# A change to a kernel

A Trainium2 kernel in Tile for eight cores. Each change is traced through the code before it is run; then its result is given, and at the end why.

## The inputs

From the reference program:

~~~python
D_MODEL = 2048
BATCH = 1
SEQ = 1024
DEPTH = 1
MEM_LEN = 256
EPS = 1e-6
Q_BLOCK = 128
NEG_BIG = 1e9
MLA_HEADS = 8
MLA_NOPE = 128
MLA_ROPE = 64
MLA_V = 128
MLA_Q_RANK = 512
MLA_KV_RANK = 512
ROPE_THETA = 10000.0
NSA_HEADS = 4
NSA_DK = 192
NSA_DV = 128
CMP_LEN = 32
CMP_STRIDE = 16
SLC_LEN = 64
SLC_TOPN = 16
WIN = 512
MEM_HEADS = 4
MEM_DH = 128
MLA_WIDTH = MLA_HEADS * MLA_V
NSA_WIDTH = NSA_HEADS * NSA_DV
MEM_WIDTH = MEM_HEADS * MEM_DH
MIX_WIDTH = MLA_WIDTH + NSA_WIDTH + MEM_WIDTH
IN_SPLITS = (
    MLA_Q_RANK, MLA_KV_RANK, MLA_ROPE, MLA_WIDTH,
    NSA_HEADS * NSA_DK, NSA_DK, NSA_DV, NSA_DK, NSA_DV,
    NSA_DK, NSA_DV, 3 * NSA_HEADS, NSA_WIDTH,
    MEM_WIDTH, MEM_WIDTH,
)
D_IN = sum(IN_SPLITS)
kernel_name = "hybrid_mla_nsa_memory_block"
_drawn_inputs = setup_float32
def setup_float32(seed: int = 0) -> dict:
    key = jax.random.key(0)
    ks = jax.random.split(key, 20)
    def nrm(k, shape, scale):
        return jax.random.normal(k, shape, jnp.float32) * scale
    def gain(k, shape):
        return 1.0 + 0.01 * jax.random.normal(k, shape, jnp.float32)
    return {
        "x": nrm(ks[0], (BATCH, SEQ, D_MODEL), 1.0),
        "mem": nrm(ks[1], (BATCH, MEM_LEN, D_MODEL), 1.0),
        "norm_g": gain(ks[2], (DEPTH, D_MODEL)),
        "w_in": nrm(ks[3], (DEPTH, D_MODEL, D_IN), D_MODEL ** -0.5),
        "q_norm_g": gain(ks[4], (DEPTH, MLA_Q_RANK)),
        "w_uq": nrm(ks[5], (DEPTH, MLA_Q_RANK, MLA_HEADS * (MLA_NOPE + MLA_ROPE)), MLA_Q_RANK ** -0.5),
        "kv_norm_g": gain(ks[6], (DEPTH, MLA_KV_RANK)),
        "w_ukv": nrm(ks[7], (DEPTH, MLA_KV_RANK, MLA_HEADS * (MLA_NOPE + MLA_V)), MLA_KV_RANK ** -0.5),
        "cmp_pe_k": nrm(ks[8], (DEPTH, CMP_LEN, NSA_DK), 0.02),
        "cmp_pe_v": nrm(ks[9], (DEPTH, CMP_LEN, NSA_DV), 0.02),
        "cmp_w1k": nrm(ks[10], (DEPTH, CMP_LEN * NSA_DK, NSA_DK), (CMP_LEN * NSA_DK) ** -0.5),
        "cmp_w2k": nrm(ks[11], (DEPTH, NSA_DK, NSA_DK), NSA_DK ** -0.5),
        "cmp_w1v": nrm(ks[12], (DEPTH, CMP_LEN * NSA_DV, NSA_DV), (CMP_LEN * NSA_DV) ** -0.5),
        "cmp_w2v": nrm(ks[13], (DEPTH, NSA_DV, NSA_DV), NSA_DV ** -0.5),
        "mem_norm_g": gain(ks[14], (DEPTH, D_MODEL)),
        "w_mem_kv": nrm(ks[15], (DEPTH, D_MODEL, 2 * MEM_WIDTH), D_MODEL ** -0.5),
        "w_out": nrm(ks[16], (DEPTH, MIX_WIDTH, D_MODEL), MIX_WIDTH ** -0.5),
        "final_norm_g": gain(ks[17], (D_MODEL,)),
    }
def setup_float32(seed=0):
    import zlib
    import numpy as np
    out = dict(_drawn_inputs(seed))
    spreads = {}
    factors = {'norm_g': 8.0,
     'q_norm_g': 8.0,
     'kv_norm_g': 8.0,
     'cmp_pe_k': 8.0,
     'cmp_pe_v': 64.0,
     'cmp_w1k': 4.211,
     'cmp_w2k': 4.26,
     'mem_norm_g': 8.0,
     'final_norm_g': 31.896}
    for name, (base, spread) in spreads.items():
        noise = np.random.default_rng([zlib.crc32(name.encode()), seed]).standard_normal(out[name].shape)
        drawn = base * np.exp(spread * noise) if base else spread * noise
        out[name] = __import__('jax').numpy.asarray(drawn.astype(out[name].dtype))
    for name, factor in factors.items():
        out[name] = (out[name] * factor).astype(out[name].dtype)
    return out
def setup_inputs():
    return {k: jnp.asarray(v).astype(jnp.bfloat16) for k, v in setup_float32(0).items()}
~~~

## The kernel

This version passes the check below. Parts that the changes do not touch are left out, as marked.

~~~python
import numpy as np
import ml_dtypes
from contextlib import ExitStack
import concourse.bass as bass
import concourse.tile as tile
from concourse import mybir
from concourse.libnrt import PhysicalAddress, get_dma_mask_from_physical, logical_to_physical_core_id
from concourse.kernels.custom_comms.mesh import (
    tile_mesh_allgather_device,
    tile_mesh_alltoall_device,
)
F32 = mybir.dt.float32
F16 = mybir.dt.float16
BF16 = mybir.dt.bfloat16
ACT = mybir.ActivationFunctionType
ALU = mybir.AluOpType
AX = mybir.AxisListType
NEG = -1e30
GROUPS = [list(range(8))]
ALL = ("core_a", "core_b", "hbm")
OFF_LORA, OFF_KR, OFF_ZMLA, OFF_QN, OFF_KV = 0, 1024, 1088, 2112, 2880
OFF_G, OFF_ZN, OFF_QM, OFF_ZM = 3840, 3852, 4364, 4876
def input_shard_spec():
    return {
        "x": (None, ("core_a", "core_b"), None),
        "mem": (None, ALL, None),
        "w_mem_kv": (None, None, ALL),
        "cmp_w1k": (None, ALL, None),
        "cmp_w1v": (None, ALL, None),
        "cmp_pe_k": (None, ALL, None),
        "cmp_pe_v": (None, ALL, None),
        "w_uq": (None, None, ALL),
        "w_ukv": (None, None, ALL),
    }
def _tables():
    i = np.arange(128)[:, None]
    msk = np.zeros((2, 128, 1024), np.float32)
    vld = np.zeros((2, 128, 4), np.float32)
    for par in range(2):
# ... lines 40 to 44 left out
        for j in range(4):
            t = 2 * j * 128 + tt
            n = np.arange(128)[None]
            msk[par, :, 512 + 128 * j : 640 + 128 * j] = np.where((16 * n + 31 <= t) & (n < 63), 0, NEG)
            vld[par, :, j] = (t[:, 0] >= 31).astype(np.float32)
    dmask = np.where(np.arange(128)[None] <= i, 0, NEG)
    sl = 2.0 ** (-8.0 * np.arange(1, 5) / 4)
    ali = np.zeros((4, 1152), np.float32)
    for h in range(4):
        ali[h, :1024] = sl[h] * np.arange(1024)
        ali[h, 1024:1087] = sl[h] * (np.arange(63) * 16 + 15.5)
    pos = np.arange(1024, dtype=np.float32)
    inv = 10000.0 ** (-np.arange(0, 64, 2, dtype=np.float32) / 64)
# ... lines 58 to 61 left out
    return dict(
        msk=msk.astype(bf), vld=vld, dmask=dmask.astype(bf), ali=ali.astype(np.float16),
        cs=cs.astype(np.float16), id16=np.eye(128, dtype=np.float16), idbf=np.eye(128).astype(bf),
    )
ARRIVAL = (1, 2, 4, 5, 6, 3, 7)
def gather_to_rank0(tc, every, mine, stream, groups):
    sem_of = {r: i for i, g in enumerate(groups) for r in g}
    with tc.collective(replica_groups=GROUPS, shared_outs=[every[:]], sems=len(groups), stream=stream) as cc:
        for arm in tc.SwitchCoreId([mybir.EngineType.Pool], n=256):
            node, base = arm.node_id_4, arm.logical - arm.logical % 8
            phys = [logical_to_physical_core_id(base + r, node, trn_type="TRN2") for r in range(8)]
            me = arm.pa.phys
            if arm.logical == base:
                cc.wait_entry_barrier(synchronizes=[every[:]])
                for i, g in enumerate(groups):
                    inc = sum(bin(get_dma_mask_from_physical(phys[r], me)).count("1") for r in g)
                    cc.wait_inc(cc.sems[i], inc, acquire=[every[:, r - 1, :] for r in g])
            else:
                r = arm.logical - base
                pa = PhysicalAddress.from_phys(phys[0], node_id=node)
                cc.remote_dma(
                    every[:, r - 1, :], mine, remote_sem=cc.sems[sem_of[r]], pid=pa.pnc,
                    routing_id=pa.rid, dma_engine_mask=get_dma_mask_from_physical(me, phys[0]),
                )
def kernel(tc, ins, outs):
    ET = mybir.EngineType
    with tc.manual_schedule(engines={ET.PE, ET.DVE, ET.Activation, ET.SP}):
        _body(tc, ins, outs)
def _body(tc, ins, outs):
    nc = tc.nc
    out = outs[0]
    PE, DVE, SC, PL, SP = nc.tensor, nc.vector, nc.scalar, nc.gpsimd, nc.sync
    T = {k: nc.inline_tensor(v, name=f"tab_{k}") for k, v in _tables().items()}
    pid = nc.partition_id()
    par = pid % 2
    hd = pid // 2
    wv = ins["w_in"][0].rearrange("(p k) c -> p k c", k=16)
    NS = 192.0 ** -0.5
    es = ExitStack()
    with es:
        cst = es.enter_context(tc.tile_pool(name="cst", bufs=1))
        wk = es.enter_context(tc.tile_pool(name="wk", bufs=2))
        psA = es.enter_context(tc.tile_pool(name="psA", bufs=2, space=bass.MemoryType.PSUM))
        psT = es.enter_context(tc.tile_pool(name="psT", bufs=2, space=bass.MemoryType.PSUM))
        psC = es.enter_context(tc.tile_pool(name="psC", bufs=2, space=bass.MemoryType.PSUM))
        def A():
            return psA.tile([128, 1024], F32, name="A", tag="A")
        def TF():
            return psT.tile([128, 512], F32, name="T", tag="T")
        def CT():
            flip[0] ^= 1
            return TF() if flip[0] else C()
        flip = [0]
        def TT():
            return TF()[:].bitcast(F16)
        def C():
            return psC.tile([128, 512], F32, name="C", tag="C")
        mhalf = cst.tile([128, 16], F32, name="mhalf")
        PL.memset(mhalf[:], -0.5)
        st1c = tc.tile_pool(name="st1", bufs=1, side="right")
        s1 = st1c.__enter__()
        atc = tc.tile_pool(name="at", bufs=1)
        at = atc.__enter__()
        e0c = tc.tile_pool(name="e0", bufs=1)
        e0 = e0c.__enter__()
        xs = e0.tile([128, 2048], BF16, name="xs")
        for h in range(2):
            SP.dma_start(xs[:, h * 1024 : h * 1024 + 1024], ins["x"][0, bass.ds(par * 128, 128), h * 1024 : h * 1024 + 1024])
        id16 = cst.tile([128, 128], F16, name="id16")
        SC.dma_start(id16[:], T["id16"][:])
        gx = cst.tile([128, 16], BF16, name="gx")
        SC.dma_start(gx[:], ins["norm_g"][0].rearrange("(p k) -> p k", k=16))
        gm = cst.tile([128, 16], BF16, name="gm")
        SC.dma_start(gm[:], ins["mem_norm_g"][0].rearrange("(p k) -> p k", k=16))
        xT = s1.tile([128, 4, 8, 16, 32], F16, name="xT")
        memT = s1.tile([128, 8, 16, 32], F16, name="memT")
        xts = e0.tile([128, 4, 16, 32], F16, name="xts")
        mts = s1.tile([128, 16, 32], F16, name="mts")
        mt0 = e0.tile([128, 16, 32], F16, name="mt0")
        ms = e0.tile([32, 2048], BF16, name="ms")
        wA = e0.tile([128, 16, 128], BF16, name="wA")
        wB = e0.tile([128, 16, 128], BF16, name="wB")
        wC = s1.tile([128, 16, 128], BF16, name="wC")
        wD = s1.tile([128, 16, 256], BF16, name="wD")
        wE = s1.tile([128, 16, 128], BF16, name="wE")
        wF = s1.tile([128, 16, 128], BF16, name="wF")
        wG = s1.tile([128, 16, 128], BF16, name="wG")
        wmk = s1.tile([128, 16, 128], BF16, name="wmk")
        is67 = (pid + 2) // 8
        is7 = (pid + 1) // 8
        oa = hd * 320 + par * 192 - is67 * 512 - is7 * 512 + OFF_KV
        ob = hd * 320 + par * 192 - is67 * 256 - is7 * (512 + 2304) + (OFF_KV + 64)
        oa = nc.s_assert_within(oa, 0, 5324)
        ob = nc.s_assert_within(ob, 0, 5324)
        SP.dma_start(ms[:], ins["mem"][0])
        SP.dma_start(wB[:, :, 0:64], wv[:, :, bass.ds(oa, 64)])
        SP.dma_start(wB[:, :, 64:128], wv[:, :, bass.ds(ob, 64)])
        def after(i, on):
            tc.add_manual_dep(
                i.ins, on.ins.name,
                mybir.DependencyInfo(mybir.DependencyClass.Sync, mybir.DependencyReason.DATA),
                reason="keeps the transfer this starts behind the exchange queued before it",
            )
        def load(dst, src, on):
            after(SP.dma_start(dst, src), on)
        def rstd_diag(src, p, nm):
            j1 = e0.tile([128, 1024], BF16, name="j1", tag="j1", bufs=1)
            j2 = e0.tile([128, 1024], BF16, name="j2", tag="j2", bufs=1)
            sa = cst.tile([128, 1], F32, name=f"sa{nm}")
            sb = cst.tile([128, 1], F32, name=f"sb{nm}")
            DVE.scalar_tensor_tensor(j2[0:p, :], src[:, 0:1024], 1.0, src[:, 0:1024], ALU.mult, ALU.mult, accum_out=sb[0:p, :])
            SC.activation(j1[0:p, :], src[:, 1024:2048], ACT.Square, accum_out=sa[0:p, :])
            DVE.tensor_scalar(sa[0:p, :], sa[0:p, :], sb[0:p, :], 2048e-6, ALU.add, ALU.add)
            r = cst.tile([128, 1], F32, name=f"r{nm}")
            PL.tensor_tensor(r[0:p, :], sa[0:p, :], mhalf[0:p, 0:1], ALU.pow)
            dg = cst.tile([128, 128], F16, name=f"dg{nm}")
            DVE.tensor_scalar(dg[0:p, 0:p], id16[0:p, 0:p], r[0:p, :], 2048.0 ** 0.5, ALU.mult, ALU.mult)
            return dg
        gxf = cst.tile([128, 16], F32, name="gxf")
        gmf = cst.tile([128, 16], F32, name="gmf")
# ... lines 182 to 187 left out
        def ev_dve(q, k0, k1):
            DVE.tensor_tensor(
                xts[:, :, 4 * q + k0 : 4 * q + k1, :],
                px[q][:, k0 * 128 : k1 * 128].rearrange("p (k c i) -> p c k i", c=4, i=32),
                gxf[:, 4 * q + k0 : 4 * q + k1].unsqueeze(1).unsqueeze(3).to_broadcast([128, 4, k1 - k0, 32]),
                ALU.mult,
            )
        def ev_act(q, k):
            SC.activation(xts[:, :, 4 * q + k, :], px[q][:, k * 128 : k * 128 + 128].rearrange("p (c i) -> p c i", c=4), ACT.Copy, scale=gxf[:, 4 * q + k : 4 * q + k + 1])
# ... lines 197 to 200 left out
        ev_dve(3, 0, 4)
        with tc.collective(replica_groups=GROUPS, shared_outs=[xT[:]], sems=4, stream="x") as cc:
            incs = [
                cc.remote_dma_broadcast_einops(
                    xT[:, c].rearrange("p r k i -> p r (k i)"), xts[:, c].rearrange("p k i -> p (k i)"),
                    remote_sem=cc.sems[c], repeat="R p f -> S p R f",
                )
                for c in range(4)
            ]
            for c in range(4):
                cc.wait_inc(cc.sems[c], incs[c], acquire=[xT[:, c]])
        dgm = rstd_diag(ms[:], 32, "m")
        DVE.tensor_copy(gmf[:], gm[:])
        msv = ms[:].rearrange("p (d k) -> p d k", k=16)
        cmm = C()
        for k in range(16):
            i = PE.matmul(cmm[:, k * 32 : k * 32 + 32], msv[:, :, k], dgm[0:32, 0:32], start=True, stop=True)
            if k == 0:
                load(wA[:], wv[:, :, bass.ds(pid * 128 + OFF_LORA, 128)], i)
        DVE.tensor_copy(mt0[:].rearrange("p k i -> p (k i)"), cmm[:])
        warm = TF()
        for k in range(18):
            PE.matmul(warm[:, 0:256], wB[:, 0, :], xs[:, 0:256], start=True, stop=True)
        w1kA = at.tile([128, 4, 192], BF16, name="w1kA")
        w1kB = at.tile([128, 2, 192], BF16, name="w1kB")
        w1v = at.tile([128, 4, 128], BF16, name="w1v")
        w1k = ins["cmp_w1k"][0].rearrange("(l d) c -> d l c", d=192)
        peA = at.tile([128, 4], BF16, name="peA")
        peB = at.tile([128, 2], BF16, name="peB")
        peV = at.tile([128, 4], BF16, name="peV")
        pk = ins["cmp_pe_k"][0].rearrange("l d -> d l")
        w2k0 = at.tile([128, 192], BF16, name="w2k0")
        w2k1 = at.tile([128, 192], BF16, name="w2k1")
        w2v = at.tile([128, 128], BF16, name="w2v")
        PL.memset(w2k1[0:64, :], 0.0)
        msk = at.tile([128, 1024], BF16, name="msk")
        vld = at.tile([128, 4], F32, name="vld")
        dmask = at.tile([128, 128], BF16, name="dmask")
        idbf = at.tile([128, 128], BF16, name="idbf")
        cs = at.tile([128, 1024], F16, name="cs")
        ali = T["ali"]
        ksB = at.tile([65, 1024], F16, name="ksB")
        kwB = at.tile([65, 1024], F16, name="kwB")
        kcmB = at.tile([65, 128], F16, name="kcmB")
        wuq_r = at.tile([128, 4, 192], BF16, name="wuq_r")
        wukv_r = at.tile([128, 4, 256], BF16, name="wukv_r")
        gqk = at.tile([128, 8], BF16, name="gqk")
        q1n = at.tile([128, 512], F16, name="q1n")
        q2n = at.tile([65, 512], F16, name="q2n")
        g4 = at.tile([128, 512], F16, name="g4")
        qm = at.tile([128, 512], F16, name="qm")
        SC.dma_start(idbf[:], T["idbf"][:])
        SC.dma_start(dmask[:], T["dmask"][:])
        SC.dma_start(vld[:], T["vld"][:].rearrange("a p c -> p a c")[:, bass.ds(par, 1), :].rearrange("p a c -> p (a c)"))
        SC.dma_start(peA[:], pk[0:128])
        SC.dma_start(peB[0:64], pk[128:192, 0:2])
        SC.dma_start(peB[64:128], pk[128:192, 2:4])
        SC.dma_start(peV[:], ins["cmp_pe_v"][0].rearrange("l d -> d l"))
        SC.dma_start(ksB[64:65, :], ali[bass.ds(hd, 1), 0:1024])
        SC.dma_start(kwB[64:65, :], ali[bass.ds(hd, 1), 0:1024])
        SC.dma_start(kcmB[64:65, :], ali[bass.ds(hd, 1), 1024:1152])
        def loads_a(on):
            load(gqk[:, 0:4], ins["q_norm_g"][0].rearrange("(k p) -> p k", p=128), on)
            load(gqk[:, 4:8], ins["kv_norm_g"][0].rearrange("(k p) -> p k", p=128), on)
            load(wuq_r[:], ins["w_uq"][0].rearrange("(k p) c -> p k c", p=128), on)
            load(wukv_r[:], ins["w_ukv"][0].rearrange("(k p) c -> p k c", p=128), on)
            load(msk[:], T["msk"][:].rearrange("a p c -> p a c")[:, bass.ds(par, 1), :].rearrange("p a c -> p (a c)"), on)
            load(cs[:], T["cs"][:], on)
        def loads_b(on):
            load(wF[:], wv[:, :, bass.ds(hd * 128 + OFF_QM, 128)], on)
            load(wmk[:], ins["w_mem_kv"][0].rearrange("(p k) c -> p k c", k=16), on)
            load(wE[:], wv[:, :, bass.ds(hd * 128 + OFF_ZN, 128)], on)
            load(wG[:], wv[:, :, bass.ds(hd * 128 + OFF_ZM, 128)], on)
            load(w1kA[:], w1k[0:128], on)
            load(w1kB[0:64], w1k[128:192, 0:2, :], on)
            load(w1kB[64:128], w1k[128:192, 2:4, :], on)
            load(w1v[:], ins["cmp_w1v"][0].rearrange("(l d) c -> d l c", d=128), on)
            load(w2k0[:], ins["cmp_w2k"][0, 0:128, :], on)
            load(w2k1[64:128, :], ins["cmp_w2k"][0, 128:192, :], on)
            load(w2v[:], ins["cmp_w2v"][0], on)
        PL.memset(wD[:, :, 192:256], 0.0)
        PL.memset(q2n[64:65, :], 1.0)
        gqkf = at.tile([128, 8], F32, name="gqkf")
        wuq = at.tile([128, 4, 256], F16, name="wuq")
        wukv = at.tile([128, 4, 256], F16, name="wukv")
        def f_wmla():
            DVE.tensor_copy(gqkf[:], gqk[:])
            for k in range(4):
                g = gqkf[:, k : k + 1]
                DVE.tensor_scalar(wuq[:, k, 0:192], wuq_r[:, k, :], g, NS, ALU.mult, ALU.mult)
                DVE.tensor_scalar(wuq[:, k, 192:224], wuq_r[:, k, 160:192], g, NS, ALU.mult, ALU.mult)
                DVE.tensor_scalar(wuq[:, k, 224:256], wuq_r[:, k, 128:160], g, NS, ALU.mult, ALU.mult)
                SC.activation(wukv[:, k, :], wukv_r[:, k, :], ACT.Copy, scale=gqkf[:, 4 + k : 5 + k])
        k2 = at.tile([65, 1024], F16, name="k2")
        PL.memset(k2[64:65, :], 0.0)
        krt = at.tile([128, 1024], F16, name="krt")
        def f_kr():
            DVE.tensor_copy(krt[0:64, :], kv_all[64:128, 7, :])
            DVE.tensor_copy(krt[64:96, :], kv_all[96:128, 7, :])
            DVE.tensor_copy(krt[96:128, :], kv_all[64:96, 7, :])
            t1 = wk.tile([128, 1024], F16, name="pt", tag="pt", bufs=3)[0:64, :]
            t2 = wk.tile([128, 1024], F16, name="pt", tag="pt", bufs=3)[0:64, :]
            DVE.tensor_tensor(t1, krt[0:64, :], cs[0:64, :], ALU.mult)
            DVE.tensor_tensor(t2, krt[64:128, :], cs[64:128, :], ALU.mult)
            DVE.tensor_tensor(k2[0:64, :], t1, t2, ALU.add)
        lora = e0.tile([128, 1024], F16, name="lora")
        ssq_s = cst.tile([128, 8], F32, name="ssq_s")
        kvs = e0.tile([128, 1024], F16, name="kvs")
        sq = e0.tile([128, 1024], BF16, name="sq", tag="sq", bufs=1)
        ones = cst.tile([128, 1], BF16, name="ones")
        PL.memset(ones[:], 1.0)
        def nat(t, c):
            return t[:, 0:1024].rearrange("p (r c i) -> p r c i", c=2, i=64)[:, :, c, :]
# ... lines 314 to 326 left out
        def nat(t, c):
            return t[:, 0:1024].rearrange("p (r c q i) -> p c r q i", c=2, q=2, i=32)[:, c]
        def psv(c):
            return c[:].rearrange("p (q r i) -> p r q i", q=2, i=32)
# ... lines 331 to 337 left out
        kv_all = cst.tile([128, 8, 1024], F16, name="kv_all")
# ... lines 339 to 347 left out
        kcB = at.tile([128, 1040], F16, name="kcB")
# ... lines 349 to 353 left out
        def add_pe(src, pe, n, nm):
            t = at.tile([128, n, 64], F16, name=f"cp{nm}")
            DVE.tensor_tensor(
                t[:, :, 0:63],
                src.rearrange("p (n l) -> p l n", l=16)[:, 0:n, :],
                pe.unsqueeze(2).to_broadcast([128, n, 63]),
                ALU.add,
            )
            return t
# ... lines 363 to 368 left out
        lora_all = cst.tile([128, 8, 1024], F16, name="lora_all")
        ssq_all = cst.tile([128, 8, 8], F32, name="ssq_all")
        with tc.collective(replica_groups=GROUPS, shared_outs=[lora_all[:], ssq_all[:]], sems=2, stream="lo") as cc:
            i0 = cc.remote_dma_broadcast_einops(lora_all[:], lora[:], remote_sem=cc.sems[0], repeat="R p f -> S p R f")
            i1 = cc.remote_dma_broadcast_einops(ssq_all[:], ssq_s[:], remote_sem=cc.sems[1], repeat="R p f -> S p R f")
            cc.wait_inc(cc.sems[0], i0, acquire=[lora_all[:]])
            cc.wait_inc(cc.sems[1], i1, acquire=[ssq_all[:]])
        c, t5 = proj(wD[:, :, 128:256], par)
        loads_a(t5)
# ... lines 378 to 383 left out
        at2c = tc.tile_pool(name="at2", bufs=1, reuse_waits="tile")
        at2 = at2c.__enter__()
        kmv_all = at2.tile([128, 8, 256], F16, name="kmv_all")
        vm = at.tile([128, 2, 128], F16, name="vm")
        def v_nat(src, nm):
            t = TT()
            for b in range(8):
                PE.transpose(t[:, b * 128 : (b + 1) * 128], src[:, b * 128 : (b + 1) * 128], id16[:])
            v = at2.tile([128, 8, 128], F16, name=nm)
            DVE.tensor_copy(v[:].rearrange("p a b -> p (a b)"), t[:])
            return v
        km = kmv_all[:, bass.ds(hd, 1), :].rearrange("p a f -> p (a f)")
        def mem_v():
            t = TT()
            for b in range(2):
                PE.transpose(t[:, b * 128 : (b + 1) * 128], kmv_all[:, bass.ds(hd + 4, 1), b * 128 : (b + 1) * 128].rearrange("p a f -> p (a f)"), id16[:])
            SC.copy(vm[:].rearrange("p a b -> p (a b)"), t[:, 0:256])
        gate = at.tile([128, 4, 3], F32, name="gate")
        def gates():
            gt = TT()
            for j in range(4):
                PE.transpose(gt[:, j * 128 : (j + 1) * 128], g4[:, j * 128 : (j + 1) * 128], id16[:])
            gview = gt[:, 0:512].rearrange("p (j c) -> p j c", c=128)[:, :, 64:67]
            SC.activation(gate[:], gview, ACT.Tanh, scale=0.5)
            DVE.tensor_scalar(gate[:], gate[:], 0.5, 0.5, ALU.mult, ALU.add)
            DVE.tensor_tensor(gate[:, :, 0:1], gate[:, :, 0:1], vld[:].unsqueeze(2), ALU.mult)
        vs = v_nat(kv_all[:, 3, :], "vs")
        vw = v_nat(kv_all[:, 5, :], "vw")
        def mem_proj():
            c, _ = proj(wF, par)
            SC.activation(qm[:], c[:], ACT.Copy, scale=128.0 ** -0.5)
            c = C()
            for k in range(16):
                PE.matmul(c[:, 0:256], wmk[:, k, :], memT[:, :, k, :], start=(k == 0), stop=(k == 15))
            kmv = cst.tile([128, 256], F16, name="kmv")
            SC.copy(kmv[:], c[:, 0:256])
            tile_mesh_allgather_device(tc, kmv_all[:], kmv[:], "R p f -> S p R f", replica_groups=GROUPS, stream="me")
        hp = at.tile([128, 192], F16, name="hp")
        hp_all = at.tile([128, 8, 192], F16, name="hp_all")
        PL.memset(hp[:], 0.0)
        cp = {}
        def compression_in():
            cp["A"] = add_pe(kvf[:, bass.ds(pid * 4, 1008)], peA[:], 4, "A")
            cp["B"] = add_pe(kcB[:, bass.ds(pid * 4, 1008)], peB[:], 2, "B")
            cp["V"] = add_pe(kvf[:, bass.ds(pid * 4 + 1024, 1008)], peV[:], 4, "V")
# ... lines 429 to 444 left out
        kcmA = at.tile([128, 128], F16, name="kcmA")
        vcm = at.tile([128, 128], F16, name="vcm")
        hs = at.tile([128, 3, 64], F32, name="hs")
        hk = at.tile([128, 3, 128], F16, name="hk")
        PL.memset(hk[:], 0.0)
        def finish_s():
            t = wk.tile([128, 512], F32, name="th", tag="th")[:, 0:384].rearrange("p (a f) -> p a f", a=2)
            PL.tensor_tensor(t, hp_all[:, 0:2, :], hp_all[:, 2:4, :], ALU.add)
            for r in (4, 6):
                PL.tensor_tensor(t, t, hp_all[:, r : r + 2, :], ALU.add)
            PL.tensor_tensor(hs[:].rearrange("p m n -> p (m n)"), t[:, 0], t[:, 1], ALU.add)
        def finish_a():
            th = at.tile([128, 3, 64], F32, name="hth")
            SC.activation(th[:], hs[:], ACT.Tanh, scale=0.5)
            DVE.scalar_tensor_tensor(hk[:, :, 0:63], th[:, :, 0:63], 1.0, hs[:, :, 0:63], ALU.add, ALU.mult)
        def finish_b():
            c = C()
            PE.matmul(c[:, 0:128], w2k0[:, 0:128], hk[:, 0, :], start=True, stop=False)
            PE.matmul(c[:, 0:128], w2k1[:, 0:128], hk[:, 1, :], start=False, stop=True)
            PE.matmul(c[:, 128:256], w2k0[:, 64:192], hk[:, 0, :], start=True, stop=False)
            PE.matmul(c[:, 128:256], w2k1[:, 64:192], hk[:, 1, :], start=False, stop=True)
            PE.matmul(c[:, 256:384], hk[:, 2, :], w2v[:], start=True, stop=True)
            DVE.tensor_scalar(kcmA[:], c[:, 0:128], 0.5, None, ALU.mult)
            DVE.tensor_scalar(kcmB[0:64, :], c[64:128, 128:256], 0.5, None, ALU.mult)
            DVE.tensor_scalar(vcm[:], c[:, 256:384], 0.5, None, ALU.mult)
        z_mla = cst.tile([128, 1024], F16, name="z_mla")
        u_n = at2.tile([128, 512], F16, name="u_n")
        u_m = at2.tile([128, 512], F16, name="u_m")
        def f_z(w, dst, sel):
            def go():
                ps, _ = proj(w, sel)
                th = wk.tile([128, 512], F32, name="th", tag="th")
                SC.activation(th[:], ps[:], ACT.Tanh, scale=0.5)
                if isinstance(sel, int):
                    for q in range(2):
                        DVE.scalar_tensor_tensor(
                            dst[:].rearrange("p (r c i) -> p c r i", c=4, i=32)[:, 2 * sel + q],
                            th[:, q * 256 : q * 256 + 256].rearrange("p (r i) -> p r i", i=32), 1.0,
                            ps[:, q * 256 : q * 256 + 256].rearrange("p (r i) -> p r i", i=32),
                            ALU.add, ALU.mult,
                        )
                else:
                    DVE.scalar_tensor_tensor(dst[:], th[:], 1.0, ps[:], ALU.add, ALU.mult)
            return go
        q1 = at2.tile([128, 1024], F16, name="q1")
        q2 = at2.tile([65, 1024], F16, name="q2")
        k1 = at2.tile([128, 1024], F16, name="k1")
        v = at2.tile([128, 8, 128], F16, name="v")
        PL.memset(q2[64:65, :], 0.0)
        fr = at.tile([128, 16], F32, name="fr")
        Fb = at2.tile([128, 1024], F16, name="Fb")
        fr16 = at.tile([128, 16], F16, name="fr16")
        fs = at.tile([128, 16], F32, name="fs")
        def f_stats():
            for i in range(2):
                DVE.reduce_sum(fs[:, 8 * i : 8 * i + 8], ssq_all[:, 4 * i : 4 * i + 4, :].rearrange("p r b -> p b r"), axis=AX.X)
            DVE.tensor_scalar(fs[:], fs[:], 1.0 / 512, 1e-6, ALU.mult, ALU.add)
            PL.tensor_tensor(fr[:], fs[:], mhalf[:], ALU.pow)
        def f_F():
            DVE.tensor_copy(fr16[:], fr[:])
            for hf in range(2):
                a = CT()
                for b in range(4):
                    PE.matmul(a[:, b * 128 : (b + 1) * 128], fr16[:, 8 + 4 * hf + b : 9 + 4 * hf + b].to_broadcast([128, 128]), id16[:], start=True, stop=True)
                SC.copy(Fb[:, hf * 512 : hf * 512 + 512], a[:])
        def lin(w, k0, c0, sl):
            c = CT()
            for k in range(4):
                PE.matmul(c[:], w[:, k, c0 : c0 + 128], lora_all[:, k0 + k, sl], start=(k == 0), stop=(k == 3))
            return c
        def f_q1(hf):
            sl = slice(hf * 512, hf * 512 + 512)
            c = lin(wuq, 0, 0, sl)
            SC.copy(q1[:, sl], c[:])
        def f_q2(hf):
            sl = slice(hf * 512, hf * 512 + 512)
            c = lin(wuq, 0, 128, sl)
            t = wk.tile([128, 512], F16, name="q2a", tag="q2a", bufs=1)
            t2 = wk.tile([64, 512], F16, name="q2b", tag="q2b", bufs=1)
            SC.copy(t[:], c[:])
            DVE.tensor_tensor(t2[:], t[64:128, :], cs[64:128, sl], ALU.mult)
            DVE.tensor_tensor(t[0:64, :], t[0:64, :], cs[0:64, sl], ALU.mult)
            DVE.tensor_tensor(q2[0:64, sl], t[0:64, :], t2[:], ALU.add)
        def f_k1(hf):
            sl = slice(hf * 512, hf * 512 + 512)
            c = lin(wukv, 4, 0, sl)
            DVE.tensor_tensor(k1[:, sl], c[:], Fb[:, sl], ALU.mult)
        def f_v(hf):
            c = CT()
            for b in range(4):
                for k in range(4):
                    PE.matmul(c[:, b * 128 : (b + 1) * 128], lora_all[:, 4 + k, hf * 512 + b * 128 : hf * 512 + (b + 1) * 128], wukv[:, k, 128:256], start=(k == 0), stop=(k == 3))
            for b in range(4):
                SC.activation(v[:, hf * 4 + b, :], c[:, b * 128 : (b + 1) * 128], ACT.Copy, scale=fr[:, 8 + hf * 4 + b : 9 + hf * 4 + b])
        o1 = at2.tile([128, 2, 8, 64], F16, name="o1")
        o1d = at2.tile([128, 4, 8, 64], F16, name="o1d")
        o2 = [cst.tile([128, 8, 128], F16, name="o20"), at2.tile([128, 8, 128], F16, name="o21")]
        def spread(t):
            src = o1[:, t].rearrange("p (c q) i -> p q c i", q=2)
            dst = o1d[:, 2 * t : 2 * t + 2].rearrange("p q (c e) i -> p e q c i", e=2)
            for e in range(2):
                DVE.tensor_copy(dst[:, e], src)
        bal = {"d": 0.0, "a": 0.0}
        class Part:
            def __init__(s, pairs, n, masks, gate, vals, tgt, col=0, qs=None):
                s.pairs, s.n, s.masks, s.gate, s.vals, s.tgt, s.col, s.qs = pairs, n, masks, gate, vals, tgt, col, qs
        class Target:
            def __init__(s, nparts, write, cols=1):
                s.left = [nparts] * cols
                s.seen = [False] * cols
                s.write, s.ps = write, None
        class Unit:
            def __init__(s, parts):
                s.parts = parts
            def S(s):
                a = A()
                s.P = wk.tile([128, 1024], F16, name="P", tag="P", bufs=3)
                off = 0
                for p in s.parts:
                    p.off = off
                    off += p.n
                    c0 = p.off
                    while c0 < p.off + p.n:
                        c1 = min(p.off + p.n, (c0 // 512 + 1) * 512)
                        r0, r1 = c0 - p.off, c1 - p.off
                        ms = [(max(m, r0), min(m + mk.shape[1], r1), m, mk) for m, mk in p.masks if m < r1 and m + mk.shape[1] > r0]
                        for i, (lh, rh) in enumerate(p.pairs):
                            PE.matmul(a[:, c0:c1], lh, rh[:, r0:r1], start=(i == 0), stop=(i == len(p.pairs) - 1 and not ms))
                        for i, (b0, b1, m, mk) in enumerate(ms):
                            PE.matmul(a[:, p.off + b0 : p.off + b1], idbf[:], mk[:, b0 - m : b1 - m], start=False, stop=(i == len(ms) - 1))
                        c0 = c1
                s.a = a
            def M(s):
                a = s.a
                np_ = len(s.parts)
                s.sm = wk.tile([128, 4], F32, name="sm", tag="sm", bufs=4)
                m = wk.tile([128, 4], F32, name="m", tag="m", bufs=4)
# ... lines 582 to 595 left out
            def D(s):
                np_ = len(s.parts)
                rc = wk.tile([128, 4], F32, name="rc", tag="rc", bufs=4)
                DVE.tensor_scalar(rc[:, 0:np_], s.sm[:, 0:np_], 1e-20, None, ALU.add)
                DVE.reciprocal(rc[:, 0:np_], rc[:, 0:np_])
                for k, p in enumerate(s.parts):
                    p.dg = wk.tile([128, 128], F16, name="dg", tag="dg", bufs=8)
# ... lines 603 to 608 left out
            def X(s):
                s.pt = wk.tile([128, 1024], F16, name="pt", tag="pt", bufs=3)
# ... lines 611 to 640 left out
        o1a = at2.tile([128, 512], F16, name="o1a")
        def w_sw(j, first):
            def go(ps):
                sl = slice(j * 128, (j + 1) * 128)
                if first:
                    DVE.tensor_copy(o1a[:, sl], ps[:, 0:128])
                else:
                    DVE.tensor_tensor(o1a[:, sl], ps[:, 0:128], o1a[:, sl], ALU.add)
            return go
        def w_cmp(ps):
            t = wk.tile([128, 512], F16, name="oc", tag="oc", bufs=1)
            DVE.tensor_tensor(t[:], ps[:], o1a[:], ALU.add)
            DVE.scalar_tensor_tensor(o1[:, 0].rearrange("p s i -> p (s i)"), t[:], 0.5, u_n[:], ALU.mult, ALU.mult)
            spread(0)
        def w_mem(ps):
            DVE.scalar_tensor_tensor(o1[:, 1].rearrange("p s i -> p (s i)"), ps[:], 0.5, u_m[:], ALU.mult, ALU.mult)
            spread(1)
        def w_o2(b):
            def go(ps):
                DVE.scalar_tensor_tensor(
                    o2[b % 2][:, b - b % 2 : b - b % 2 + 2, :], ps[:, 0:128].unsqueeze(1).to_broadcast([128, 2, 128]), 0.5,
                    z_mla[:, b * 128 : (b + 1) * 128].unsqueeze(1).to_broadcast([128, 2, 128]), ALU.mult, ALU.mult,
                )
            return go
# ... lines 665 to 681 left out
        def mla(b):
            n = (b + 1) * 128
            return Unit([Part([(q1[:, b * 128 : n], k1[:]), (q2[:, b * 128 : n], k2[:])], n, [(n - 128, dmask[:])], None, [v[:, i, :] for i in range(8)], Target(1, w_o2(b)), qs=fr[:, b : b + 1])])
# ... lines 685 to 693 left out
        fill = {i: [] for i in range(len(units) + 3)}
        fill[0] = [lambda: f_q1(0), lambda: f_q2(0)]
        fill[1] = [mem_proj]
        fill[2] = [f_z(wE, u_n, par), compression_in]
        fill[3] = [f_z(wG, u_m, par), partial_compression]
        fill[4] = [mem_v, f_F, lambda: f_q1(1), lambda: f_k1(0), lambda: f_q2(1), finish_s]
        fill[5] = [lambda: f_k1(1), lambda: f_v(0), lambda: f_v(1), finish_a]
        fill[6] = [finish_b]
        CLOSE = 3
        N = len(units)
        r1 = cst.tile([128, 4, 8, 64], F16, name="r1")
        r1v = r1[:].rearrange("p t (h a) i -> p t h (a i)", a=2)
        r2 = {1: cst.tile([128, 8, 128], F16, name="r21")}
        ob = {}
        def open_out():
            wop = es.enter_context(tc.tile_pool(name="wop", bufs=1, side="right"))
            w = ob["w"] = wop.tile([128, 16, 1024], BF16, name="w_out")
            ob["y"] = wop.tile([128, 2, 1024], F32, name="y")
            ob["xr"] = wop.tile([128, 2, 1024], BF16, name="xr")
            ob["gf"] = wop.tile([128, 1024], BF16, name="gf")
            ob["every"] = [wop.tile([128, 7, 1024], BF16, name="every1")]
            ob["yg"] = {1: wop.tile([128, 1024], F32, name="yg1")}
            ob["yo"] = {1: wop.tile([128, 1024], BF16, name="yo1")}
            wov = ins["w_out"][0].rearrange("(k p) c -> p k c", p=128)
            for c4 in list(range(8, 16)) + list(range(8)):
                SP.dma_start(w[:, c4, :], wov[:, c4, bass.ds(par * 1024, 1024)])
                if c4 == 11:
                    SP.dma_start(ob["xr"][:], ins["x"][0].rearrange("(q p) c -> p q c", q=2)[:, :, bass.ds(par * 1024, 1024)])
            SP.dma_start(ob["gf"][:], ins["final_norm_g"][bass.ds(par * 1024, 1024)].partition_broadcast(128))
        def f_out(q, n):
            def go():
                c = CT()
                sl = slice(n * 512, n * 512 + 512)
                for i in range(8):
                    PE.matmul(c[:], r1v[:, 2 * (i // 4) + q, i % 4], ob["w"][:, 8 + i, sl], start=(i == 0), stop=(i == 7))
                DVE.tensor_tensor(ob["y"][:, q, sl], c[:], ob["xr"][:, q, sl], ALU.add)
            return go
        CHUNKS = [[(0, 512), (512, 256), (768, 256)], [(0, 512), (512, 512)]]
        ssy = [cst.tile([128, len(c)], F32, name=f"ssy{q}") for q, c in enumerate(CHUNKS)]
        ssa = [cst.tile([128, 8, len(c)], F32, name=f"ssa{q}") for q, c in enumerate(CHUNKS)]
        def f_mla(q, n):
            def go():
                c = CT()
                c0, w = CHUNKS[q][n]
                sl = slice(c0, c0 + w)
                for h in range(8):
                    PE.matmul(c[:, 0:w], r2[q][:, h, :], ob["w"][:, h, sl], start=(h == 0), stop=(h == 7))
                yy = ob["y"][:, q, sl]
                DVE.tensor_tensor(yy, c[:, 0:w], yy, ALU.add)
                jk = wk.tile([128, 512], BF16, name="jk", tag="jk", bufs=1)
                SC.activation(jk[:, 0:w], yy, ACT.Square, accum_out=ssy[q][:, n : n + 1])
                DVE.tensor_tensor((ob["yg"] if q else ob["yo"])[q][:, sl], yy, ob["gf"][:, sl], ALU.mult)
                if n == len(CHUNKS[q]) - 1:
                    tile_mesh_allgather_device(tc, ssa[q][:], ssy[q][:], "R p f -> S p R f", replica_groups=GROUPS, stream=f"s{q}")
            return go
        def finalize(q, every):
            st = cst.tile([128, 1], F32, name=f"st{q}")
            ry = cst.tile([128, 1], F32, name=f"ry{q}")
            yo = ob["yo"][q]
            DVE.reduce_sum(st[:], ssa[q][:, bass.ds(hd * 2, 2), :].rearrange("p a b -> p (a b)"), axis=AX.X)
            DVE.tensor_scalar(st[:], st[:], 1.0 / 2048, 1e-6, ALU.mult, ALU.add)
            PL.tensor_tensor(ry[:], st[:], mhalf[:, 0:1], ALU.pow)
            DVE.tensor_scalar(yo[:, 0:640], ob["yg"][q][:, 0:640], ry[:], None, ALU.mult)
            SC.activation(yo[:, 640:1024], ob["yg"][q][:, 640:1024], ACT.Copy, scale=ry[:])
            gather_to_rank0(tc, every, yo[:], f"f{q}", [(1, 2), (4, 5, 6), (3, 7)])
        def finalize_at_rank0(every, own):
            gather_to_rank0(tc, every, ob["yo"][0][:], "f0", [(1,), (2, 4), (5, 6), (3, 7)])
            st = cst.tile([128, 4], F32, name="st0")
            ry = cst.tile([128, 4], F32, name="ry0")
            DVE.reduce_sum(st[:], ssa[0][:].rearrange("p (c e) b -> p c (e b)", e=2), axis=AX.X)
            DVE.tensor_scalar(st[:], st[:], 1.0 / 2048, 1e-6, ALU.mult, ALU.add)
            PL.tensor_tensor(ry[:], st[:], mhalf[:, 0:4], ALU.pow)
            DVE.tensor_scalar(own[:], ob["yo"][0][:], ry[:, 0:1], None, ALU.mult)
            for R in ARRIVAL:
                c = R // 2
                DVE.tensor_scalar(every[:, R - 1, :], every[:, R - 1, :], ry[:, c : c + 1], None, ALU.mult)
        fill[13] = [f_out(1, 0)]
        fill[14] = [f_out(1, 1)]
        fill[15] = [f_out(0, 0)]
        fill[16] = [f_mla(1, 0)]
        fill[17] = [f_mla(1, 1)]
        fill[18] = [lambda: finalize(1, ob["every"][0]), f_out(0, 1)]
        for i in range(N + 3):
# ... lines 777 to 782 left out
            if 0 <= i - 1 < N:
                units[i - 1].D()
            if 0 <= i - 3 < N and i > N:
                units[i - 3].V()
            for f in fill.get(i, []):
                f()
            if i == CLOSE:
                st1c.__exit__(None, None, None)
                open_out()
            if 0 <= i - 3 < N and i <= N:
                units[i - 3].V()
            if i - 3 == n_nsa - 1:
                tile_mesh_alltoall_device(tc, r1[:], o1d[:], "R p t S i -> S p t R i", replica_groups=GROUPS, stream="a1")
            if i - 3 == n_nsa + 2:
                tile_mesh_alltoall_device(tc, r2[1][:], o2[1][:], replica_groups=GROUPS, stream="a2")
        o2last = o2[0]
        at2c.__exit__(None, None, None)
        atc.__exit__(None, None, None)
        fin = es.enter_context(tc.tile_pool(name="fin", bufs=1, reuse_waits="tile"))
        r2[0] = fin.tile([128, 8, 128], F16, name="r20")
        tile_mesh_alltoall_device(tc, r2[0][:], o2last[:], replica_groups=GROUPS, stream="a3")
        ob["yo"][0] = fin.tile([128, 1024], BF16, name="yo0")
        own = fin.tile([128, 1024], BF16, name="own")
        every0 = lora_all[:].bitcast(BF16)
        for n in range(3):
            f_mla(0, n)()
        finalize_at_rank0(every0, own)
        for core in tc.Switch({mybir.EngineType.SP: pid}, n=8):
            if core:
                continue
            for q, every, mine in ((1, ob["every"][0], ob["yo"][1]), (0, every0, own)):
                SP.dma_start(out[0, q * 128 : q * 128 + 128, 0:1024], mine[:])
                for R in ARRIVAL:
                    b, c0 = 2 * (R // 2) + q, (R % 2) * 1024
                    SP.dma_start(out[0, b * 128 : b * 128 + 128, c0 : c0 + 1024], every[:, R - 1, :])
~~~

## The check

Each version is built for the chip and then run in the instruction-level simulator with its race detector on. The run must end, and the outputs must be finite and agree with the reference within bounds. A version can fail by a data race, a semaphore race, a deadlock, NaN or inf, wrong values, a read of memory that it has not written, or a refusal by the build. The simulator fills memory that was never written with NaN and refuses most reads of bytes that still belong to an earlier tile. Tile gives a tile its slot at its first write; tiles of one tag take their slots in the order in which the code first writes them, while other ready work may be reordered; a deadlock over slots is found when the kernel is built.

## Change 1, to the kernel above

~~~diff
--- before.py
+++ after.py
@@ -64,23 +64,25 @@
         cs=cs.astype(np.float16), id16=np.eye(128, dtype=np.float16), idbf=np.eye(128).astype(bf),
     )
 ARRIVAL = (1, 2, 4, 5, 6, 3, 7)
-def gather_to_rank0(tc, every, mine, stream, groups):
-    sem_of = {r: i for i, g in enumerate(groups) for r in g}
-    with tc.collective(replica_groups=GROUPS, shared_outs=[every[:]], sems=len(groups), stream=stream) as cc:
-        for arm in tc.SwitchCoreId([mybir.EngineType.Pool], n=256):
-            node, base = arm.node_id_4, arm.logical - arm.logical % 8
-            phys = [logical_to_physical_core_id(base + r, node, trn_type="TRN2") for r in range(8)]
-            me = arm.pa.phys
-            if arm.logical == base:
-                cc.wait_entry_barrier(synchronizes=[every[:]])
-                for i, g in enumerate(groups):
+def gather_to_rank0(tc, cc, parts, first):
+    for arm in tc.SwitchCoreId([mybir.EngineType.Pool], n=256):
+        node, base = arm.node_id_4, arm.logical - arm.logical % 8
+        phys = [logical_to_physical_core_id(base + r, node, trn_type="TRN2") for r in range(8)]
+        me = arm.pa.phys
+        if arm.logical == base:
+            if first is not None:
+                cc.wait_entry_barrier(synchronizes=first)
+            for buf, _, groups in parts:
+                for sem, g in groups:
                     inc = sum(bin(get_dma_mask_from_physical(phys[r], me)).count("1") for r in g)
-                    cc.wait_inc(cc.sems[i], inc, acquire=[every[:, r - 1, :] for r in g])
-            else:
-                r = arm.logical - base
-                pa = PhysicalAddress.from_phys(phys[0], node_id=node)
+                    cc.wait_inc(sem, inc, acquire=[buf[:, r - 1, :] for r in g])
+        else:
+            r = arm.logical - base
+            pa = PhysicalAddress.from_phys(phys[0], node_id=node)
+            for buf, mine, groups in parts:
+                (sem,) = [sm for sm, g in groups if r in g]
                 cc.remote_dma(
-                    every[:, r - 1, :], mine, remote_sem=cc.sems[sem_of[r]], pid=pa.pnc,
+                    buf[:, r - 1, :], mine, remote_sem=sem, pid=pa.pnc,
                     routing_id=pa.rid, dma_engine_mask=get_dma_mask_from_physical(me, phys[0]),
                 )
 def kernel(tc, ins, outs):
@@ -156,6 +158,7 @@
         SP.dma_start(ms[:], ins["mem"][0])
         SP.dma_start(wB[:, :, 0:64], wv[:, :, bass.ds(oa, 64)])
         SP.dma_start(wB[:, :, 64:128], wv[:, :, bass.ds(ob, 64)])
+        SP.dma_start(wA[:, 0:8], wv[:, 0:8, bass.ds(pid * 128 + OFF_LORA, 128)])
         def after(i, on):
             tc.add_manual_dep(
                 i.ins, on.ins.name,
@@ -214,9 +217,10 @@
         msv = ms[:].rearrange("p (d k) -> p d k", k=16)
         cmm = C()
         for k in range(16):
-            i = PE.matmul(cmm[:, k * 32 : k * 32 + 32], msv[:, :, k], dgm[0:32, 0:32], start=True, stop=True)
+            mm = PE.matmul(cmm[:, k * 32 : k * 32 + 32], msv[:, :, k], dgm[0:32, 0:32], start=True, stop=True)
             if k == 0:
-                load(wA[:], wv[:, :, bass.ds(pid * 128 + OFF_LORA, 128)], i)
+                load(wA[:, 8:16], wv[:, 8:16, bass.ds(pid * 128 + OFF_LORA, 128)], mm)
+                m0 = mm
         DVE.tensor_copy(mt0[:].rearrange("p k i -> p (k i)"), cmm[:])
         warm = TF()
         for k in range(18):
@@ -249,16 +253,16 @@
         q2n = at.tile([65, 512], F16, name="q2n")
         g4 = at.tile([128, 512], F16, name="g4")
         qm = at.tile([128, 512], F16, name="qm")
-        SC.dma_start(idbf[:], T["idbf"][:])
-        SC.dma_start(dmask[:], T["dmask"][:])
-        SC.dma_start(vld[:], T["vld"][:].rearrange("a p c -> p a c")[:, bass.ds(par, 1), :].rearrange("p a c -> p (a c)"))
-        SC.dma_start(peA[:], pk[0:128])
-        SC.dma_start(peB[0:64], pk[128:192, 0:2])
-        SC.dma_start(peB[64:128], pk[128:192, 2:4])
-        SC.dma_start(peV[:], ins["cmp_pe_v"][0].rearrange("l d -> d l"))
-        SC.dma_start(ksB[64:65, :], ali[bass.ds(hd, 1), 0:1024])
-        SC.dma_start(kwB[64:65, :], ali[bass.ds(hd, 1), 0:1024])
-        SC.dma_start(kcmB[64:65, :], ali[bass.ds(hd, 1), 1024:1152])
+        load(idbf[:], T["idbf"][:], m0)
+        load(dmask[:], T["dmask"][:], m0)
+        load(vld[:], T["vld"][:].rearrange("a p c -> p a c")[:, bass.ds(par, 1), :].rearrange("p a c -> p (a c)"), m0)
+        load(peA[:], pk[0:128], m0)
+        load(peB[0:64], pk[128:192, 0:2], m0)
+        load(peB[64:128], pk[128:192, 2:4], m0)
+        load(peV[:], ins["cmp_pe_v"][0].rearrange("l d -> d l"), m0)
+        load(ksB[64:65, :], ali[bass.ds(hd, 1), 0:1024], m0)
+        load(kwB[64:65, :], ali[bass.ds(hd, 1), 0:1024], m0)
+        load(kcmB[64:65, :], ali[bass.ds(hd, 1), 1024:1152], m0)
         def loads_a(on):
             load(gqk[:, 0:4], ins["q_norm_g"][0].rearrange("(k p) -> p k", p=128), on)
             load(gqk[:, 4:8], ins["kv_norm_g"][0].rearrange("(k p) -> p k", p=128), on)
@@ -743,10 +747,10 @@
                 jk = wk.tile([128, 512], BF16, name="jk", tag="jk", bufs=1)
                 SC.activation(jk[:, 0:w], yy, ACT.Square, accum_out=ssy[q][:, n : n + 1])
                 DVE.tensor_tensor((ob["yg"] if q else ob["yo"])[q][:, sl], yy, ob["gf"][:, sl], ALU.mult)
-                if n == len(CHUNKS[q]) - 1:
+                if q and n == len(CHUNKS[q]) - 1:
                     tile_mesh_allgather_device(tc, ssa[q][:], ssy[q][:], "R p f -> S p R f", replica_groups=GROUPS, stream=f"s{q}")
             return go
-        def finalize(q, every):
+        def finalize(q):
             st = cst.tile([128, 1], F32, name=f"st{q}")
             ry = cst.tile([128, 1], F32, name=f"ry{q}")
             yo = ob["yo"][q]
@@ -755,12 +759,15 @@
             PL.tensor_tensor(ry[:], st[:], mhalf[:, 0:1], ALU.pow)
             DVE.tensor_scalar(yo[:, 0:640], ob["yg"][q][:, 0:640], ry[:], None, ALU.mult)
             SC.activation(yo[:, 640:1024], ob["yg"][q][:, 640:1024], ACT.Copy, scale=ry[:])
-            gather_to_rank0(tc, every, yo[:], f"f{q}", [(1, 2), (4, 5, 6), (3, 7)])
-        def finalize_at_rank0(every, own):
-            gather_to_rank0(tc, every, ob["yo"][0][:], "f0", [(1,), (2, 4), (5, 6), (3, 7)])
+        def scale_at_rank0(every, own):
             st = cst.tile([128, 4], F32, name="st0")
             ry = cst.tile([128, 4], F32, name="ry0")
-            DVE.reduce_sum(st[:], ssa[0][:].rearrange("p (c e) b -> p c (e b)", e=2), axis=AX.X)
+            DVE.tensor_copy(ssa[0][:, 7, :], ssy[0][:])
+            DVE.tensor_tensor(st[:, 0:1], ssa[0][:, 0, 0:1], ssa[0][:, 0, 1:2], ALU.add)
+            DVE.reduce_sum(st[:, 1:4], ssa[0][:, 1:7, :].rearrange("p (c e) b -> p c (e b)", e=2), axis=AX.X)
+            t = cst.tile([128, 4], F32, name="st0b")
+            DVE.reduce_sum(t[:, 0:1], ssa[0][:, 7, :], axis=AX.X)
+            DVE.scalar_tensor_tensor(st[:, 0:1], st[:, 0:1], ssa[0][:, 0, 2:3], t[:, 0:1], ALU.add, ALU.add)
             DVE.tensor_scalar(st[:], st[:], 1.0 / 2048, 1e-6, ALU.mult, ALU.add)
             PL.tensor_tensor(ry[:], st[:], mhalf[:, 0:4], ALU.pow)
             DVE.tensor_scalar(own[:], ob["yo"][0][:], ry[:, 0:1], None, ALU.mult)
@@ -772,7 +779,7 @@
         fill[15] = [f_out(0, 0)]
         fill[16] = [f_mla(1, 0)]
         fill[17] = [f_mla(1, 1)]
-        fill[18] = [lambda: finalize(1, ob["every"][0]), f_out(0, 1)]
+        fill[18] = []
         for i in range(N + 3):
             if i < N:
                 units[i].S()
@@ -804,9 +811,19 @@
         ob["yo"][0] = fin.tile([128, 1024], BF16, name="yo0")
         own = fin.tile([128, 1024], BF16, name="own")
         every0 = lora_all[:].bitcast(BF16)
-        for n in range(3):
-            f_mla(0, n)()
-        finalize_at_rank0(every0, own)
+        every1 = ob["every"][0]
+        finalize(1)
+        with tc.collective(replica_groups=GROUPS, shared_outs=[every1[:], every0, ssa[0][:]], sems=7, stream="f") as cc:
+            sm = cc.sems
+            gather_to_rank0(tc, cc, [(every1[:], ob["yo"][1][:], [(sm[0], (1, 2, 4)), (sm[1], (5, 6, 3, 7))])], [every1[:], every0, ssa[0][:]])
+            f_out(0, 1)()
+            for n in range(3):
+                f_mla(0, n)()
+            gather_to_rank0(tc, cc, [
+                (ssa[0][:], ssy[0][:], [(sm[2], (1, 2, 3, 4, 5, 6, 7))]),
+                (every0, ob["yo"][0][:], [(sm[3], (1,)), (sm[4], (2, 4)), (sm[5], (5, 6)), (sm[6], (3, 7))]),
+            ], None)
+        scale_at_rank0(every0, own)
         for core in tc.Switch({mybir.EngineType.SP: pid}, n=8):
             if core:
                 continue
~~~

### Trace

1. The hunks in order.
 - `gather_to_rank0` takes an open `cc` and a list of `(buf, mine, groups)`; rank 0's arm calls `wait_entry_barrier` only when `first` is given.
 - `wA` is loaded in two halves: `[:, 0:8]` early on SP, `[:, 8:16]` behind matmul k = 0. The matmul handle is renamed `mm` and kept as `m0`.
 - Ten table loads move from the SC queue to SP through `load(..., m0)`.
 - `f_mla` starts the statistics allgather only for q = 1.
 - `finalize` loses its gather. `finalize_at_rank0` becomes `scale_at_rank0`, with a copy into `ssa[0][:, 7, :]`, split sums and a new tile `st0b`.
 - `fill[18]` is emptied. `finalize(1)` and `f_out(0, 1)` move behind the loop. One collective "f" with 7 semaphores covers `every1`, `every0` and `ssa[0]`.

2. The halves of `wA`. The slices 0:8 and 8:16 cover all 16 k rows, and source and destination use the same k range. The tile is new in `e0`, so no old reader exists. `load` is defined before its use, and `m0 = mm` is set on trip k = 0. Trips 1 to 15 only overwrite `mm`. Both halves are tracked writes of `wA`, so each reader waits for the half that it reads. This closes.

3. The table loads. SP holds its written order. Does a load on SP wait for something that needs a later SP load? `m0` is the first `cmm` matmul; it needs `ms` (on SP, earlier) and `dgm`, which needs `id16` (on SC, earlier). None of `idbf`, `dmask`, `vld`, `peA`, `peB`, `peV` or the three `ali` rows feeds `m0`. Destinations and shapes are unchanged, and plain copies are legal on SP. No cycle.

4. The first gather. Rank 0 waits on the entry barrier, then on `sm[0]` for ranks 1, 2, 4 and on `sm[1]` for 5, 6, 3, 7. Rank 1 finds `(sem,) = [sm[0]]`, rank 4 `sm[0]`, rank 7 `sm[1]`; each rank has one match, so the unpacking holds. Rank r writes `every1[:, r-1, :]`, rows 0 to 6 of a seven-row tile. The expected count sums the mask bits of the same ranks, and each sender uses the mask from itself to rank 0. Counts agree.

5. The second gather. `sm[2]` counts all seven `ssy[0]` transfers, and `sm[3]` to `sm[6]` count `every0`. No semaphore is shared with part one, so no other increment can meet a wait. `first` is None, so rank 0 takes no second barrier; the first one already named `every0` and `ssa[0]`. `lora_all` was last read in `f_v`, `f_k1` and the q parts, in fills up to 5, ahead of this barrier. Transfer sizes match: `ssy[0]` is [128, 3] F32 and `ssa[0][:, r-1, :]` is [128, 3] F32. Rows 0 to 6 are written by ranks 1 to 7.

6. Can the Pool waits on rank 0 block forever? Ranks 1 to 7 send `yo[1]` after `finalize(1)`, which needs the "s1" allgather, issued from fill 17. They send `ssy[0]` after `f_mla(0, 2)`, which needs `r2[0]` from "a3", issued before `finalize(1)`. No sender waits for something that rank 0 starts only after those Pool waits. No deadlock follows from the printed lines.

7. The moved compute. `f_out(0, 1)` reads `r1v` (in `cst`) and `ob["w"]`, `ob["xr"]` (in `wop`), which outlive `at2` and `at`. It writes `y[:, 0, 512:1024]` before `f_mla(0, 1)` and `f_mla(0, 2)` read columns 512:768 and 768:1024. `f_mla(0, 0)` reads 0:512, written by fill 15. `finalize(1)` reads `yg1`, complete after fill 17. All bytes exist.

8. The sums on rank 0. Core pairs share a row block: c = 0 is ranks 0 and 1, c = 1 is ranks 2 and 3. With rank r in row r-1, rows 1:7 group as (1,2), (3,4), (5,6), that is ranks (2,3), (4,5), (6,7). Those fill `st[:, 1:4]`. Column 0 takes row 0, columns 0 and 1, then adds column 2 and `t`, the sum of row 7, which is a copy of rank 0's own `ssy[0]`. The result is right for rank 0. Scalar operands are F32 [128, 1] in SBUF, legal on DVE.

9. Who writes `ssa[0]` on the other cores? `scale_at_rank0(every0, own)` sits under no switch, so all eight cores execute
 `DVE.tensor_tensor(st[:, 0:1], ssa[0][:, 0, 0:1], ssa[0][:, 0, 1:2], ALU.add)` and the `reduce_sum` over `ssa[0][:, 1:7, :]`.
 Formerly `tile_mesh_allgather_device(tc, ssa[q][:], ...)` filled all eight rows on every core. It is now under `if q and ...`, so for q = 0 it never runs. The remote transfers go only to `pid=pa.pnc` of `phys[0]`. Only row 7 is written locally, by the `tensor_copy`.

10. Could older bytes make that read defined? `ssa0` is a tile of its own in `cst`, one buffer, its name used once, in a pool open to the end. No memset of it is printed. Listing it in `shared_outs` and in `acquire` moves no bytes on core 1. So on core 1 the DVE reads bytes 0 to 83 per partition (7 rows of 12 bytes) that nothing on that core wrote. `every0` differs: it aliases `lora_all`, which every core received in the "lo" exchange.

11. Does the value go further? If the read went through, NaN from the fill would enter `st`, pass through `ALU.pow` into `ry`, and multiply `own` and rows 0 to 6 of `every0`. On cores 1 to 7 the output switch does `continue` for nonzero `core`, so nothing of this is stored to `out`. Rank 0's output stays right. The fault is therefore the read itself, not the final numbers.

12. A race on the other cores' sources? Row `every0` on a sender is local scratch, while the remote source is `ob["yo"][0]`, which `scale_at_rank0` only reads. `ssy[0]` likewise is only read by the copy. On rank 0 the copy writes row 7, disjoint from rows 0 to 6. No conflict.

13. Space: `st0b` adds 16 bytes per partition; growth is negligible.

14. Weighing. The exchange, semaphores and rank 0 arithmetic close. The certain fault on every schedule is that cores 1 to 7 read rows 0 to 6 of `ssa[0]`, which nothing writes there since the q = 0 allgather went. It should be met as a read of never-written memory, with NaN as the form in which it may be reported. Some chance of passing remains because none of it reaches an output.

Verdict before the run: it reads memory that it has not written, or goes out of bounds (chance of passing: 22 in 100).

### Result

The version read memory that it had not written, or went out of bounds.

~~~text
concourse.bass_interp.WorkerFailure: Worker process crashed during simulation: 2 (exit code 1), 3 (exit code 1), 4 (exit code 1), 5 (exit code 1), 6 (exit code 1), 7 (exit code 1), 8 (exit code 1)
Worker 2 raised RuntimeError: Attempt to read data for sbuf tensor ssa0_771 (id: 112) accessed memory that's uninitialized
(The other workers' errors are in this exception's `raised`, and on stderr.)
~~~

## Trying a fix

Step 9 found it, and step 10 its bytes: workers 2 to 8 are cores 1 to 7, and `ssa0_771` is `ssa[0]`. Rows 0 to 6 need defined bytes on every core; a write before the entry barrier supplies them without splitting `scale_at_rank0` by core. `every0` has no such gap.

~~~diff
--- before.py
+++ after.py
@@ -736,4 +736,5 @@
         ssy = [cst.tile([128, len(c)], F32, name=f"ssy{q}") for q, c in enumerate(CHUNKS)]
         ssa = [cst.tile([128, 8, len(c)], F32, name=f"ssa{q}") for q, c in enumerate(CHUNKS)]
+        PL.memset(ssa[0][:, 0:7, :], 0.0)
         def f_mla(q, n):
             def go():
~~~

The memset covers rows 0 to 6 and the copy covers row 7, so every read of `ssa[0]` is defined. Cores 1 to 7 get finite factors, near 1000 where the sum is zero, and store none of them. On rank 0 the memset must precede the peers' writes; the barrier names `ssa[0][:]`, which should order it. No tile is added. The main risk is a race or count fault in the two-part exchange that the crash hid. Chance of passing: 77 in 100.

The patched version passed the check.

The passing run confirms that defined bytes in rows 0 to 6 of `ssa[0]` cure the fault for the check; no second fault showed. It was not run on a chip. The zeros are placeholders on cores 1 to 7, whose factors stay unused in `out`. The patch only quiets the check: those cores still compute a result that nothing uses, and by the code core 0 stores the same rows with or without the memset. The entry barrier gains one write to wait for. Running `scale_at_rank0` on core 0 alone would be another place.

## Why change 1 failed

The simulator refuses a DVE read of SBUF bytes that nothing has written, neither that core nor a transfer from a peer. The condition `if q and n == len(CHUNKS[q]) - 1:` brought the case about: before the change, for q = 0 too, `tile_mesh_allgather_device` filled `ssa[0]` on every core. By the code, a chip's output would not be harmed: only core 0 passes `if core: continue`, and its rows all arrive.

On a chip. Only the checker objects to this; by the code and the pages no harm to the result on a chip follows (not run).

The trace in hindsight. Step 9 decided it, with step 10 excluding an earlier writer.

Step 4 is false in "Rank 0 waits on the entry barrier, then on `sm[0]`", and step 6 in "those Pool waits": `wait_inc` by default only declares a count and executes nothing; later accesses to the acquired buffers wait. The absence of deadlock in step 6 still holds, and the patched version ran to its end.

The NaN that step 14 allows as the form of the report did not appear: the message reports an uninitialized read. Step 11's path of NaN through `ry` was not run to its end.

The 84 bytes in step 10 and the ten loads in step 3 recount correctly. The 16 bytes in step 13 are the data of `st0b`; its slot is padded to 32 bytes per partition, which is still negligible. The result bears out step 10: listing `ssa[0]` in `shared_outs` does not count as a write on the senders.

To carry over. When an allgather is replaced by a gather to one core, check every read of the gathered buffer that still executes on all cores, and find which of those bytes are still written on each non-receiving core, by the core itself or by a transfer from a peer.
